# A change to a kernel

A Trainium2 kernel in Tile for eight cores. Each change is traced through the code before it is run; then its result is given, and at the end why.

## The inputs

From the reference program:

~~~python
D_MODEL = 2048
BATCH = 1
SEQ = 256
DEPTH = 1
PLE_DIM = 256
EPS = 1e-6
GM_CHUNK = 128
GM_GROUP_DIM = 128
GM_GROUPS = D_MODEL // 256
GM_WIDTH = GM_GROUPS * GM_GROUP_DIM
DN_HEAD_DIM = 128
DN_HEADS = D_MODEL // DN_HEAD_DIM
DN_WIDTH = DN_HEADS * DN_HEAD_DIM
DN_CONV = 4
DN_CHUNK = 64
D_FF = ((-(-(8 * D_MODEL) // 3) + 255) // 256) * 256
IN_SIZES = (2 * GM_WIDTH, 3 * DN_WIDTH, DN_WIDTH, DN_HEADS, DN_HEADS, 2 * D_MODEL)
IN_WIDTH = sum(IN_SIZES)
IN_SPLIT_POINTS = tuple(int(c) for c in np.cumsum(IN_SIZES)[:-1])
kernel_name = "hybrid_gmlp_gated_deltanet_block"
~~~

The reference program's inputs, by name, type and shape, before any split over the cores:

~~~text
x: bfloat16 [1, 256, 2048]
p: bfloat16 [1, 1, 256, 256]
norm_mix: bfloat16 [1, 2048]
w_in: bfloat16 [1, 2048, 14368]
gm_v_norm: bfloat16 [1, 1024]
gm_w_s: bfloat16 [1, 8, 128, 128]
gm_b_s: bfloat16 [1, 8, 128]
dn_conv_w: bfloat16 [1, 4, 6144]
dn_a_log: bfloat16 [1, 16]
dn_dt_bias: bfloat16 [1, 16]
dn_out_norm: bfloat16 [1, 128]
w_branch_a: bfloat16 [1, 1024, 2048]
w_branch_b: bfloat16 [1, 2048, 2048]
w_out: bfloat16 [1, 2048, 2048]
norm_ffn: bfloat16 [1, 2048]
w_gate_up: bfloat16 [1, 2048, 11264]
w_down: bfloat16 [1, 5632, 2048]
ple_norm: bfloat16 [1, 2048]
w_ple_gate: bfloat16 [1, 2048, 2048]
w_ple_proj: bfloat16 [1, 256, 2048]
norm_final: bfloat16 [2048]
~~~

## The kernel

This version passes the check below. Parts that the changes do not touch are left out, as marked.

~~~python
import numpy as np
import ml_dtypes
from concourse import mybir
import concourse.bass as bass
F16 = mybir.dt.float16
F32 = mybir.dt.float32
BF = mybir.dt.bfloat16
ACT = mybir.ActivationFunctionType
ALU = mybir.AluOpType
EPS = 1e-6
ALL = ("core_a", "core_b", "hbm")
GROUPS = [list(range(8))]
DFF = 5632
FC = DFF // 8
def input_shard_spec():
    return {
        "gm_v_norm": (None, ALL),
        "gm_w_s": (None, ALL, None, None),
        "gm_b_s": (None, ALL, None),
        "dn_a_log": (None, ALL),
        "dn_dt_bias": (None, ALL),
# ... lines 22 to 24 left out
        "norm_ffn": (None, ALL),
        "w_down": (None, ALL, None),
        "ple_norm": (None, ALL),
# ... lines 28 to 31 left out
def _constants():
    j = np.arange(128)[:, None]
    i = np.arange(128)[None, :]
    same = (j // 64) == (i // 64)
    f32 = [np.eye(128), (same & (j <= i)), same]
    f16 = [same & (j <= i), same & (j < i)]
# ... lines 38 to 46 stand in the diff
def kernel(tc, ins, outs):
    nc = tc.nc
    out = outs[0]
    pid = nc.partition_id()
    V, S, G, T = nc.vector, nc.scalar, nc.gpsimd, nc.tensor
    c32_np, c16_np = _constants()
    c32_d = nc.inline_tensor(c32_np)
    c16_d = nc.inline_tensor(c16_np)
    import contextlib
    es = contextlib.ExitStack()
# ... lines 57 to 65 stand in the diff
        stage_a = tc.sbuf_pool(name="stageA", bufs=1)
        PA = stage_a.__enter__()
        def ring(shape, dt, name):
            return WR.tile(shape, dt, name=name, tag="w")
        def x8(shape, dt, name):
# ... lines 71 to 73 left out
        def mm_ps(name):
            return MM.tile([128, 512], F32, name=name, tag="mm")
        def dn_ps(name, shape, dt=F32):
            return DN.tile(shape, dt, name=name, tag="dn")
        def tp_ps(name, shape, dt=F16):
            return TP.tile(shape, dt, name=name, tag="tp")
        w_in = ins["w_in"][0].rearrange("(k p) n -> p k n", p=128)
        x_d = ins["x"][0].rearrange("(t p) d -> p t d", p=128)
# ... lines 82 to 102 stand in the diff
            if len(bulk) >= 3:
                tc.add_manual_dep(
                    ins_.ins, bulk[-3].ins.name,
                    mybir.DependencyInfo(mybir.DependencyClass.Sync, mybir.DependencyReason.DATA),
                    reason="bulk loads in flight",
                )
            bulk.append(ins_)
        def wcols(name, base, n, split=2):
            t = ring([128, 16, n], BF, name)
            step = 16 // split
# ... lines 113 to 141 stand in the diff
        load(wba_a[:], ins["w_branch_a"][0].rearrange("(k p) n -> p k n", p=128))
        wba_b = ring([128, 16, 256], BF, "w_brb")
        wb_v = ins["w_branch_b"][0].rearrange("(k p) n -> p k n", p=128)
        for k in (0, 8):
            load(wba_b[:, k : k + 8, :], wb_v[:, k : k + 8, :])
        wout = ring([128, 16, 256], BF, "w_out")
        wo_v = ins["w_out"][0].rearrange("(k p) n -> p k n", p=128)
        for k in (0, 8):
            load(wout[:, k : k + 8, :], wo_v[:, k : k + 8, :])
        x_own = P.tile([128, 2, 256], BF, name="x_own")
        load(x_own[:], x_d[:, :, bass.ds(pid * 256, 256)])
        pT_in = P.tile([128, 2, 256], BF, name="p_sb")
        load(pT_in[:], ins["p"][0, 0].rearrange("(t p) d -> p t d", p=128))
        wpp = P.tile([128, 2, 256], BF, name="w_pp")
        load(wpp[:], ins["w_ple_proj"][0].rearrange("(k p) n -> p k n", p=128))
        gfin = P.tile([128, 256], BF, name="gfin")
        load(gfin[:], ins["norm_final"][:].unsqueeze(0).to_broadcast([128, 256]))
        wgu_v = ins["w_gate_up"][0].rearrange("(k p) n -> p k n", p=128)
        wgu = []
        for k in range(0, 16, 3):
            n = min(3, 16 - k)
            t_ = ring([128, n, 2, FC], BF, f"w_gu{k}")
            load(t_[:, :, 0, :], wgu_v[:, k : k + n, bass.ds(pid * FC, FC)])
            load(t_[:, :, 1, :], wgu_v[:, k : k + n, bass.ds(pid * FC + DFF, FC)])
            wgu.append(t_)
        wd_v = ins["w_down"][0]
        wd = [ring([128, 2, 2048], BF, f"w_d{q}") for q in range(3)]
# ... lines 169 to 171 left out
        wpg = ring([128, 16, 256], BF, "w_pg")
        wpg_v = ins["w_ple_gate"][0].rearrange("(k p) n -> p k n", p=128)
        for k in (0, 8):
            load(wpg[:, k : k + 8, :], wpg_v[:, k : k + 8, :])
        I32 = c32[:, 0:128]
        U32 = c32[:, 128:256]
# ... lines 178 to 185 stand in the diff
        idh = P.tile([128, 128], F16, name="idh")
        V.tensor_copy(idh[:], idb[:])
        onesb = P.tile([128, 128], BF, name="onesb")
# ... lines 189 to 198 stand in the diff
            t = W2.tile([128, n], F32, name="rs_t", tag=f"rs_t{n}")
            V.tensor_scalar(out=t[:], in0=ss, scalar1=1.0 / d, scalar2=EPS, op0=ALU.mult, op1=ALU.add)
# ... lines 201 to 215 stand in the diff
        for t in range(2):
            ss = W2.tile([128, 2], F32, name="xss", tag="xss")
            S.activation(xsj[:, t, :1024], x_sb[:, t, :1024], ACT.Square, accum_out=ss[:, 0:1])
            V.scalar_tensor_tensor(
                out=xsj[:, t, 1024:], in0=x_sb[:, t, 1024:], scalar=1.0, in1=x_sb[:, t, 1024:],
                op0=ALU.mult, op1=ALU.mult, accum_out=ss[:, 1:2],
            )
            st = W2.tile([128, 1], F32, name="xst", tag="xst")
            V.tensor_add(st[:], ss[:, 0:1], ss[:, 1:2])
# ... lines 225 to 231 stand in the diff
                    out=hT[:, kk : kk + 4, t * 128 : (t + 1) * 128], in0=ps[:, 0:4, :],
                    in1=g_mix[:, kk : kk + 4].unsqueeze(2).to_broadcast([128, 4, 128]), op=ALU.mult,
                )
                for k in range(4, 8):
                    S.activation(
                        hT[:, kk + k, t * 128 : (t + 1) * 128], ps[:, k, :], ACT.Copy,
                        scale=g_mix[:, kk + k : kk + k + 1],
                    )
        def proj_fm(w, c0, n=256):
            ps = mm_ps("pfm")
# ... lines 242 to 268 stand in the diff
                T.matmul(
                    pba[:, t, :], lhsT=hT[:, k, t * 128 : (t + 1) * 128], rhs=wba[:, k, :],
                    start=(k == 0), stop=(k == 15),
                )
        ba = PA.tile([128, 2, 4], F32, name="ba")
        V.tensor_copy(ba[:], pba[:])
        sm = lambda name: PA.tile([128, 2, 2], F32, name=name)
        beta = sm("beta")
# ... lines 277 to 292 stand in the diff
        )
        pg = dn_ps("pg", [128, 8])
# ... lines 295 to 320 stand in the diff
                out=dec[:, a, :], in0=growp[:, a, :], scalar1=gcs[:, a : a + 1], scalar2=0.0,
# ... lines 322 to 370 stand in the diff
        on = PA.tile([128, 4, 128], F16, name="on")
# ... lines 372 to 416 stand in the diff
                V.tensor_scalar(out=kbg[:, a, :], in0=ptk[:, h, :], scalar1=begc[:, a : a + 1], scalar2=None, op0=ALU.mult)
                S.activation(ktl[:, a, :], ptk[:, h, :], ACT.Copy, scale=etl[:, a : a + 1])
# ... lines 419 to 430 stand in the diff
                first = t == 0 and c == 0
# ... lines 432 to 438 stand in the diff
                for h in range(2):
                    a = 2 * t + h
                    T.matmul(po[r, h, :], lhsT=qkT[r, a, r], rhs=vn[r, a, :], start=True, stop=first)
                    if not first:
                        T.matmul(po[r, h, :], lhsT=qdT[:, h, t * 128 + c * 64 : t * 128 + c * 64 + 64], rhs=Sst[:, h, :], start=False, stop=True)
                if not (t == 1 and c == 1):
                    psn = dn_ps("psn", [128, 2, 128])
                    for h in range(2):
                        T.matmul(psn[:, h, :], lhsT=ktl[r, 2 * t + h, :], rhs=vn[r, 2 * t + h, :], start=True, stop=True)
                    if first:
                        V.tensor_copy(Sst[:], psn[:])
                    else:
                        for h in range(2):
                            V.scalar_tensor_tensor(
                                out=Sst[:, h, :], in0=Sst[:, h, :], scalar=egrow[:, 2 * t + h, c * 64 + 63 : c * 64 + 64],
                                in1=psn[:, h, :], op0=ALU.mult, op1=ALU.add,
                            )
            oss = W2.tile([128, 2], F32, name="oss", tag="oss")
# ... lines 457 to 463 stand in the diff
            for h in range(2):
                T.transpose(pto[:, h, :], on[:, 2 * t + h, :], idh[:])
            V.scalar_tensor_tensor(
# ... lines 467 to 496 stand in the diff
        vnorm = PA.tile([128, 2, 128], F16, name="vnorm")
        for t in range(2):
            V.tensor_scalar(out=vnorm[:, t, :], in0=gv[:, t, :], scalar1=rv[:, t : t + 1], scalar2=None, op0=ALU.mult)
        wst = PA.tile([128, 128], BF, name="wst")
        psw = tp_ps("psw", [128, 128], BF)
        T.transpose(psw[:], ws_sb[:], idb[:])
        causal = PA.tile([128, 128], BF, name="causal")
        V.memset(causal[:], 1.0)
        G.affine_select(out=causal[:], in_=causal[:], pattern=[[1, 128]], compare_op=ALU.is_ge, fill=0.0, base=0, channel_multiplier=-1)
        V.tensor_tensor(out=wst[:], in0=psw[:], in1=causal[:], op=ALU.mult)
        psv = dn_ps("psv", [128, 2, 128])
        for t in range(2):
            T.matmul(psv[:, t, :], lhsT=vnorm[:, t, :], rhs=wst[:], start=True, stop=True)
        ya = P.tile([128, 256], F16, name="ya")
        yat = PA.tile([128, 2, 128], F32, name="yat")
        V.scalar_tensor_tensor(
            out=yat[:], in0=psv[:], scalar=g_gmv, in1=bs_bc[:].unsqueeze(1).to_broadcast([128, 2, 128]),
            op0=ALU.mult, op1=ALU.add,
# ... lines 515 to 530 stand in the diff
            pst = tp_ps("pst", [128, 2, 128], BF)
            for k in range(2):
                T.transpose(pst[:, k, :], pT_in[:, t, k * 128 : (k + 1) * 128], idb[:])
            V.tensor_copy(pT[:, :, t * 128 : (t + 1) * 128], pst[:])
        pph = P.tile([128, 2, 256], F32, name="pph")
        for t in range(2):
            ps = mm_ps("pph_ps")
            for k in range(2):
                T.matmul(ps[:, :256], lhsT=pT[:, k, t * 128 : (t + 1) * 128], rhs=wpp[:, k, :], start=(k == 0), stop=(k == 1))
            S.mul(pph[:, t, :], ps[:, :256], 0.5)
# ... lines 541 to 547 stand in the diff
            for k in range(8):
                T.matmul(ps[:, :256], lhsT=wba_a[:, k, m * 128 : (m + 1) * 128], rhs=ya_all[:, k, :], start=(k == 0), stop=(k == 7))
            V.tensor_tensor(out=ma[:, m, :], in0=ps[:, :256], in1=gates[:, m, :], op=ALU.mult)
        stage_a.__exit__(None, None, None)
        PB = es.enter_context(tc.sbuf_pool(name="stageB", bufs=1, reuse_waits="tile"))
        mT = [P.tile([128, 2, 128], F16, name=f"mT{t}") for t in range(2)]
# ... lines 554 to 556 left out
        x1p = [P.tile([128, 129], F32, name=f"x1p{t}") for t in range(2)]
# ... lines 558 to 560 left out
        x2p = [P.tile([128, 129], F32, name=f"x2p{t}") for t in range(2)]
        x2_all_ = x8([128, 2, 8, 129], F32, "x2_all")
        x2_all = [x2_all_[:, t] for t in range(2)]
        x3p = [P.tile([128, 129], F32, name=f"x3p{t}") for t in range(2)]
# ... lines 565 to 567 left out
        fT = PB.tile([128, 2, 6, 128], F16, name="fT")
        def branch(t):
            sl = slice(t * 128, (t + 1) * 128)
            ps = mm_ps("pb")
# ... lines 572 to 577 left out
            tmp = W2.tile([128, 2, 128], F32, name="mtmp", tag="mtmp")
            V.tensor_tensor(out=tmp[:], in0=ps[:, :256].rearrange("p (m i) -> p m i", m=2), in1=gates[:, 2:4, sl], op=ALU.mult)
            V.tensor_tensor(out=mT[t][:], in0=tmp[:], in1=ma[:, :, sl], op=ALU.add)
            allgather(mT_all[t], mT[t][:], "R p h f -> S p R h f")
        def send_norm(src32, t, gcol, dst, dst_all):
            xh = W2.tile([128, 256], F16, name="xh", tag="xh")
            V.tensor_copy(xh[:], src32)
            jk = W2.tile([128, 256], BF, name="njunk", tag="njunk")
            S.activation(jk[:], src32, ACT.Square, accum_out=dst[t][:, 128:129])
            pt = tp_ps("ptn", [128, 2, 128])
            for m in range(2):
                T.transpose(pt[:, m, :], xh[:, m * 128 : (m + 1) * 128], idh[:])
            V.tensor_tensor(
                out=dst[t][:, 0:128].bitcast(F16).rearrange("p (m i) -> p m i", m=2), in0=pt[:],
                in1=gsc[:, gcol : gcol + 2].unsqueeze(2).to_broadcast([128, 2, 128]), op=ALU.mult,
            )
            allgather(dst_all[t], dst[t][:], "R p f -> S p R f")
        def recv_rstd(all_t, name, scale):
            ss = W2.tile([128, 1], F32, name="rss", tag="rss")
            V.tensor_reduce(out=ss[:], in_=all_t[:, :, 128], axis=mybir.AxisListType.X, op=ALU.add)
            r = rstd(ss[:], 1, 2048, name)
            r2 = P.tile([128, 1], F32, name=name + "s")
            V.tensor_scalar(out=r2[:], in0=r[:], scalar1=scale, scalar2=None, op0=ALU.mult)
            return r2
        def attn_out(t):
            ps = mm_ps("po_")
            for k in range(16):
                T.matmul(ps[:, :256], lhsT=mT_all[t][:, k // 2, k % 2, :], rhs=wout[:, k, :], start=(k == 0), stop=(k == 15))
            V.tensor_tensor(out=x1[:, t, :], in0=ps[:, :256], in1=x_own[:, t, :], op=ALU.add)
            send_norm(x1[:, t, :], t, 0, x1p, x1_all)
        def ffn_up(t):
            r = recv_rstd(x1_all[t], f"rf{t}", 16.0)
            pr = dn_ps("prb", [128, 128])
            T.matmul(pr[:], lhsT=r[:, 0:1].to_broadcast([128, 128]), rhs=I32, start=True, stop=True)
# ... lines 612 to 634 stand in the diff
                    ps = mm_ps("pd")
                    for m in range(6):
                        n = 128 if m < 5 else 64
                        wv_ = wd[m // 2][:n, m % 2, :].rearrange("p (s f) -> p s f", s=8)[:, q * 4 : q * 4 + 4, c * 128 : (c + 1) * 128]
                        T.matmul(ps[:].rearrange("p (s f) -> p s f", s=4), lhsT=fT[:n, t, m, :], rhs=wv_, start=(m == 0), stop=(m == 5))
                    dst = rsp[t][c][:, q * 4 : q * 4 + 4, :]
                    if q == 0:
                        S.copy(dst, ps[:].rearrange("p (s f) -> p s f", s=4))
                    else:
                        V.tensor_copy(dst, ps[:].rearrange("p (s f) -> p s f", s=4))
                alltoall(rs_all[t][c][:], rsp[t][c][:], "R p S f -> S p R f")
        def residual2(t):
            ps = dn_ps("prs", [128, 2, 128])
            for c in range(2):
                for r in range(8):
                    T.matmul(ps[:, c, :], lhsT=idh[:], rhs=rs_all[t][c][:, r, :], start=(r == 0), stop=(r == 7))
            V.tensor_tensor(out=x2[:, t, :], in0=ps[:].rearrange("p c f -> p (c f)"), in1=x1[:, t, :], op=ALU.add)
            send_norm(x2[:, t, :], t, 2, x2p, x2_all)
            G.tensor_tensor(out=x2[:, t, :], in0=x2[:, t, :], in1=pph[:, t, :], op=ALU.add)
        def ple(t):
            r = recv_rstd(x2_all[t], f"rp{t}", 8.0)
            ps = mm_ps("pple")
# ... lines 657 to 661 left out
            th = W2.tile([128, 256], F32, name="th", tag="th")
            S.activation(th[:], ps[:, :256], ACT.Tanh, scale=r[:, 0:1])
            V.tensor_tensor(out=th[:], in0=th[:], in1=pph[:, t, :], op=ALU.mult)
            V.tensor_tensor(out=th[:], in0=th[:], in1=x2[:, t, :], op=ALU.add)
            jk = W2.tile([128, 256], BF, name="fjunk", tag="njunk")
            S.activation(jk[:], th[:], ACT.Square, accum_out=x3p[t][:, 128:129])
            V.tensor_tensor(out=x3p[t][:, 0:128].bitcast(F16), in0=th[:], in1=gfs[:], op=ALU.mult)
            allgather(x3_all[t][:], x3p[t][:], "R p f -> S p R f")
        def finish(t):
            r = recv_rstd(x3_all[t][:], f"rz{t}", 64.0)
            ob = y4([128, 8, 256], BF, f"ob{t}")
            V.tensor_scalar(out=ob[:, 0:4, :], in0=x3_all[t][:, 0:4, 0:128].bitcast(F16), scalar1=r[:, 0:1], scalar2=None, op0=ALU.mult)
            S.activation(ob[:, 4:8, :], x3_all[t][:, 4:8, 0:128].bitcast(F16), ACT.Copy, scale=r[:, 0:1])
# ... lines 675 to 691 left out
~~~

## The check

Each version is built for the chip and then run in the instruction-level simulator with its race detector on. The run must end, and the outputs must be finite and agree with the reference within bounds. A version can fail by a data race, a semaphore race, a deadlock, NaN or inf, wrong values, a read of memory that it has not written, or a refusal by the build. The simulator fills memory that was never written with NaN and refuses most reads of bytes that still belong to an earlier tile. Tile gives a tile its slot at its first write; tiles of one tag take their slots in the order in which the code first writes them, while other ready work may be reordered; a deadlock over slots is found when the kernel is built.

## Change 1, to the kernel above

~~~diff
--- before.py
+++ after.py
@@ -38,9 +38,9 @@
     for b in (1, 2, 4, 8, 16, 32):
         blk = (j // (2 * b)) == (i // (2 * b))
         low = blk & (j % (2 * b) >= b) & (i % (2 * b) < b)
-        f16.append(-1.0 * low)
-    low0 = f16[2]
-    f16.append(low0.T)
+        f16.append(-1.0 * (low if b == 1 else low.T))
+        if b == 1:
+            f16.append(-1.0 * low.T)
     c32 = np.concatenate([np.asarray(t, np.float32) for t in f32], axis=1)
     c16 = np.concatenate([np.asarray(t, np.float16) for t in f16], axis=1)
     return np.ascontiguousarray(c32), np.ascontiguousarray(c16)
@@ -57,9 +57,9 @@
     with es:
         P = es.enter_context(tc.sbuf_pool(name="main", bufs=1))
         W2 = es.enter_context(tc.sbuf_pool(name="work2", bufs=2))
-        MM = es.enter_context(tc.psum_pool(name="mm", bufs=3))
-        DN = es.enter_context(tc.psum_pool(name="dn", bufs=3))
-        TP = es.enter_context(tc.psum_pool(name="tp", bufs=2))
+        MM = es.enter_context(tc.psum_pool(name="mm", bufs=2))
+        DN = es.enter_context(tc.psum_pool(name="dn", bufs=5))
+        TP = es.enter_context(tc.psum_pool(name="tp", bufs=1))
         WR = es.enter_context(tc.sbuf_pool(name="ring", bufs=10))
         X8 = es.enter_context(tc.sbuf_pool(name="x8", bufs=3))
         Y4 = es.enter_context(tc.sbuf_pool(name="y4", bufs=3))
@@ -82,21 +82,10 @@
         x_sb = x8([128, 2, 2048], BF, "x_sb")
         for t in range(2):
             nc.sync.dma_start(out=x_sb[:, t, :], in_=x_d[:, t, :])
-        NPRM = 46
-        prm = PA.tile([128, 128], BF, name="prm")
-        V.memset(prm[:], 0.0)
         nm = lambda a, r: a.rearrange("(r f) -> r f", f=128)
-        S.dma_start(out=prm[0:16, :], in_=nm(ins["norm_mix"][0], 16))
-        cw = ins["dn_conv_w"][0].rearrange("j (s c f) -> j s c f", s=3, f=128)
-        for j in range(4):
-            S.dma_start(
-                out=prm[16 + 6 * j : 22 + 6 * j, :],
-                in_=cw[j, :, bass.ds(pid * 2, 2), :],
-            )
-        S.dma_start(out=prm[40:42, :], in_=nm(ins["norm_ffn"][0], 2))
-        S.dma_start(out=prm[42:44, :], in_=nm(ins["ple_norm"][0], 2))
-        S.dma_start(out=prm[44:45, :], in_=nm(ins["gm_v_norm"][0], 1))
-        S.dma_start(out=prm[45:46, :], in_=nm(ins["dn_out_norm"][0], 1))
+        prma = PA.tile([16, 128], BF, name="prma")
+        nc.sync.dma_start(out=prma[:], in_=nm(ins["norm_mix"][0], 16))
+        prmb = PA.tile([30, 128], BF, name="prmb")
         bulk = []
         def load(dst, src):
             ins_ = nc.sync.dma_start(out=dst, in_=src)
@@ -113,29 +102,38 @@
             for k in range(0, 16, step):
                 load(t[:, k : k + step, :], w_in[:, k : k + step, bass.ds(pid * n + base, n)])
             return t
-        wk = wcols("wk", 4096, 256)
+        def small(dst, src):
+            nc.sync.dma_start(out=dst, in_=src)
+        wk = wcols("wk", 4096, 256, 4)
+        cw = ins["dn_conv_w"][0].rearrange("j (s f) -> (j s) f", s=3)
+        small(prmb[0:12, :], cw[:, bass.ds(pid * 256, 128)])
+        small(prmb[12:24, :], cw[:, bass.ds(pid * 256 + 128, 128)])
+        alog = PA.tile([128, 2], BF, name="alog")
+        dtb = PA.tile([128, 2], BF, name="dtb")
+        small(alog[:], ins["dn_a_log"][0:1, :].to_broadcast([128, 2]))
+        small(dtb[:], ins["dn_dt_bias"][0:1, :].to_broadcast([128, 2]))
         wba = PA.tile([128, 16, 4], BF, name="wba")
         load(wba[:, :, 0:2], w_in[:, :, bass.ds(pid * 2 + 10240, 2)])
         load(wba[:, :, 2:4], w_in[:, :, bass.ds(pid * 2 + 10256, 2)])
-        wq = wcols("wq", 2048, 256)
-        wv = wcols("wv", 6144, 256)
+        small(prmb[24:26, :], nm(ins["norm_ffn"][0], 2))
+        small(prmb[26:28, :], nm(ins["ple_norm"][0], 2))
+        small(prmb[28:29, :], nm(ins["gm_v_norm"][0], 1))
+        small(prmb[29:30, :], nm(ins["dn_out_norm"][0], 1))
         c32 = P.tile([128, 384], F32, name="c32")
         load(c32[:], c32_d[:])
         c16 = P.tile([128, 9 * 128], F16, name="c16")
         load(c16[:], c16_d[:])
-        alog = PA.tile([128, 2], BF, name="alog")
-        dtb = PA.tile([128, 2], BF, name="dtb")
-        S.dma_start(out=alog[:], in_=ins["dn_a_log"][0:1, :].to_broadcast([128, 2]))
-        S.dma_start(out=dtb[:], in_=ins["dn_dt_bias"][0:1, :].to_broadcast([128, 2]))
+        wq = wcols("wq", 2048, 256)
+        wv = wcols("wv", 6144, 256)
+        wz = wcols("wz", 8192, 256)
         wgm = ring([128, 16, 256], BF, "wgm")
         for base, o in ((1024, 0), (0, 128)):
             for k in (0, 8):
                 load(wgm[:, k : k + 8, o : o + 128], w_in[:, k : k + 8, bass.ds(pid * 128 + base, 128)])
         ws_sb = PA.tile([128, 128], BF, name="ws_sb")
-        S.dma_start(out=ws_sb[:], in_=ins["gm_w_s"][0, 0])
+        small(ws_sb[:], ins["gm_w_s"][0, 0])
         bs_bc = PA.tile([128, 128], BF, name="bs_bc")
-        S.dma_start(out=bs_bc[:], in_=ins["gm_b_s"][0].to_broadcast([128, 128]))
-        wz = wcols("wz", 8192, 256)
+        small(bs_bc[:], ins["gm_b_s"][0].to_broadcast([128, 128]))
         wga = wcols("wga", 10272, 256)
         wgb = wcols("wgb", 12320, 256)
         wba_a = ring([128, 8, 256], BF, "w_bra")
@@ -178,8 +176,8 @@
         B32 = c32[:, 256:384]
         m_incl = c16[:, 0:128]
         m_strict = c16[:, 128:256]
-        m_lvl = [c16[:, 256 + 128 * l : 384 + 128 * l] for l in range(6)]
-        m_lvl0T = c16[:, 1024:1152]
+        m_low0 = c16[:, 256:384]
+        m_lvlT = [c16[:, 384 + 128 * l : 512 + 128 * l] for l in range(6)]
         from concourse.masks import make_identity
         idb = P.tile([128, 128], BF, name="idb")
         make_identity(nc, idb[:])
@@ -189,10 +187,6 @@
         V.memset(onesb[:], 1.0)
         mhalf = P.tile([128, 16], F32, name="mhalf")
         V.memset(mhalf[:], -0.5)
-        epst = P.tile([128, 1], F32, name="epst")
-        V.memset(epst[:], EPS)
-        lnq = P.tile([128, 1], F32, name="lnq")
-        V.memset(lnq[:], float(-0.5 * np.log(128.0)))
         def bc(ap, n):
             return ap.to_broadcast([128, n])
         def rstd(ss, n, d, name):
@@ -201,15 +195,10 @@
             r = P.tile([128, n], F32, name=name)
             G.tensor_tensor(out=r[:], in0=t[:], in1=mhalf[:, :n], op=ALU.pow)
             return r
-        pps = tp_ps("pps", [128, 128], BF)
-        T.transpose(pps[:], prm[:], idb[:])
-        prmT = P.tile([128, NPRM], F32, name="prmT")
-        V.tensor_copy(prmT[:], pps[:, :NPRM])
-        g_mix = prmT[:, 0:16]
-        g_ffn = prmT[:, 40:42]
-        g_ple = prmT[:, 42:44]
-        g_gmv = prmT[:, 44:45]
-        g_dno = prmT[:, 45:46]
+        g_mix = P.tile([128, 16], F32, name="g_mix")
+        ppa = tp_ps("ppa", [128, 16], BF)
+        T.transpose(ppa[:], prma[:], idb[0:16, 0:16])
+        V.tensor_copy(g_mix[:], ppa[:])
         xs = x8([128, 2, 2048], F16, "xs")
         hT = x8([128, 16, 256], F16, "hT")
         xsj = xs[:].bitcast(BF)
@@ -225,7 +214,7 @@
             r = rstd(st[:], 1, 2048, f"xr{t}")
             V.tensor_scalar(out=xs[:, t, :], in0=x_sb[:, t, :], scalar1=r[:, 0:1], scalar2=None, op0=ALU.mult)
             for kk in range(0, 16, 8):
-                ps = tp_ps("xT", [128, 8, 128])
+                ps = dn_ps("xT", [128, 8, 128], F16)
                 for k in range(8):
                     T.transpose(ps[:, k, :], xs[:, t, (kk + k) * 128 : (kk + k + 1) * 128], idh[:])
                 V.tensor_tensor(
@@ -242,27 +231,61 @@
             for k in range(16):
                 T.matmul(ps[:, :n], lhsT=w[:, k, c0 : c0 + 128], rhs=hT[:, k, :], start=(k == 0), stop=(k == 15))
             return ps
+        def allgather(dst, src, pattern, stream=None):
+            with tc.collective(replica_groups=GROUPS, shared_outs=[dst], sems=1, stream=stream) as cc:
+                (recv,) = cc.sems
+                inc = cc.remote_dma_broadcast_einops(dst, src, remote_sem=recv, repeat=pattern)
+                cc.wait_inc(recv, inc, acquire=[dst])
+        def alltoall(dst, src, pattern, stream=None):
+            with tc.collective(replica_groups=GROUPS, shared_outs=[dst], sems=1, stream=stream) as cc:
+                (recv,) = cc.sems
+                inc = cc.remote_dma_broadcast_einops(dst, src, remote_sem=recv, rearrange=pattern)
+                cc.wait_inc(recv, inc, acquire=[dst])
+        prmT = P.tile([128, 30], F32, name="prmT")
+        ppb = tp_ps("ppb", [128, 30], BF)
+        T.transpose(ppb[:], prmb[:], idb[0:30, 0:30])
+        V.tensor_copy(prmT[:], ppb[:])
+        g_gmv = prmT[:, 28:29]
+        g_dno = prmT[:, 29:30]
         diag = PA.tile([128, 24, 128], BF, name="diag")
-        for q in range(24):
-            G.tensor_scalar(
-                out=diag[:, q, :], in0=idb[:], scalar1=prmT[:, 16 + q : 17 + q], scalar2=None, op0=ALU.mult
-            )
         pre = PA.tile([128, 6, 260], F16, name="pre")
         V.memset(pre[:, :, 0:3], 0.0)
         act6 = PA.tile([128, 6, 256], F16, name="act6")
-        def conv(sidx, h, w):
+        sq = PA.tile([128, 4, 256], BF, name="sq")
+        silu_i = []
+        def after(inst, other):
+            tc.add_manual_dep(
+                inst.ins, other.ins.name,
+                mybir.DependencyInfo(mybir.DependencyClass.NoSync, mybir.DependencyReason.DATA),
+                reason="activation table groups",
+            )
+        def conv_diag(sidx):
+            for h in range(2):
+                for j in range(4):
+                    q = h * 12 + j * 3 + sidx
+                    V.tensor_scalar(
+                        out=diag[:, q, :], in0=idb[:], scalar1=prmT[:, q : q + 1], scalar2=None, op0=ALU.mult
+                    )
+        def conv_in(sidx, h, w):
             ti = sidx * 2 + h
             ps = proj_fm(w, h * 128)
             V.tensor_copy(pre[:, ti, 3:259], ps[:, :256])
+        def conv(sidx, h):
+            ti = sidx * 2 + h
             pc = dn_ps("pconv", [128, 256])
             for j in range(4):
                 T.matmul(
-                    pc[:], lhsT=diag[:, j * 6 + ti, :], rhs=pre[:, ti, j : j + 256],
+                    pc[:], lhsT=diag[:, h * 12 + j * 3 + sidx, :], rhs=pre[:, ti, j : j + 256],
                     start=(j == 0), stop=(j == 3),
                 )
-            S.activation(act6[:, ti, :], pc[:], ACT.Silu)
-        conv(1, 0, wk)
-        conv(1, 1, wk)
+            si = S.activation(act6[:, ti, :], pc[:], ACT.Silu)
+            after(si, last_exp)
+            silu_i.append(si)
+            if sidx < 2:
+                V.tensor_tensor(out=sq[:, ti, :], in0=act6[:, ti, :], in1=act6[:, ti, :], op=ALU.mult)
+        conv_diag(1)
+        conv_in(1, 0, wk)
+        conv_in(1, 1, wk)
         pba = dn_ps("pba", [128, 2, 4])
         for t in range(2):
             for k in range(16):
@@ -277,16 +300,17 @@
         S.activation(beta[:], ba[:, :, 0:2], ACT.Exp, scale=-1.0)
         V.tensor_scalar_add(beta[:], beta[:], 1.0)
         V.reciprocal(beta[:], beta[:])
+        bflat = beta[:].rearrange("p t h -> p (t h)")
         zz, az, gg = sm("zz"), sm("az"), sm("gg")
         V.tensor_tensor(
             out=zz[:], in0=ba[:, :, 2:4], in1=dtb[:].unsqueeze(1).to_broadcast([128, 2, 2]), op=ALU.add
         )
-        S.activation(az[:], zz[:], ACT.Abs)
-        S.activation(az[:], az[:], ACT.Exp, scale=-1.0)
+        V.scalar_tensor_tensor(out=az[:], in0=zz[:], scalar=-1.0, in1=zz[:], op0=ALU.mult, op1=ALU.min)
+        S.activation(az[:], az[:], ACT.Exp)
+        ea = PA.tile([128, 2], F32, name="ea")
+        S.activation(ea[:], alog[:], ACT.Exp)
         S.activation(az[:], az[:], ACT.Ln, bias=1.0)
         V.scalar_tensor_tensor(out=zz[:], in0=zz[:], scalar=0.0, in1=az[:], op0=ALU.max, op1=ALU.add)
-        ea = PA.tile([128, 2], F32, name="ea")
-        S.activation(ea[:], alog[:], ACT.Exp)
         V.scalar_tensor_tensor(
             out=gg[:], in0=zz[:], scalar=-1.0, in1=ea[:].unsqueeze(1).to_broadcast([128, 2, 2]),
             op0=ALU.mult, op1=ALU.mult,
@@ -295,26 +319,11 @@
         ggf = gg[:].rearrange("p t h -> p (t h)")
         T.matmul(pg[:, 0:4], lhsT=U32, rhs=ggf, start=True, stop=True)
         T.matmul(pg[:, 4:8], lhsT=B32, rhs=ggf, start=True, stop=True)
+        growp = dn_ps("growp", [128, 4, 128])
+        for a in range(4):
+            T.matmul(growp[:, a, :], lhsT=ggf[:, a : a + 1].to_broadcast([128, 128]), rhs=U32, start=True, stop=True)
         gcs = PA.tile([128, 8], F32, name="gcs")
         V.tensor_copy(gcs[:], pg[:])
-        egc = PA.tile([128, 4], F32, name="egc")
-        S.activation(egc[:], gcs[:, 0:4], ACT.Exp)
-        begc = PA.tile([128, 4], F32, name="begc")
-        V.tensor_mul(begc[:], egc[:], beta[:].rearrange("p t h -> p (t h)"))
-        etl = PA.tile([128, 4], F32, name="etl")
-        V.tensor_sub(etl[:], gcs[:, 4:8], gcs[:, 0:4])
-        S.activation(etl[:], etl[:], ACT.Exp)
-        growp = dn_ps("growp", [128, 4, 128])
-        browp = dn_ps("browp", [128, 4, 128])
-        bflat = beta[:].rearrange("p t h -> p (t h)")
-        for a in range(4):
-            T.matmul(growp[:, a, :], lhsT=ggf[:, a : a + 1].to_broadcast([128, 128]), rhs=U32, start=True, stop=True)
-        for a in range(4):
-            T.matmul(browp[:, a, :], lhsT=bflat[:, a : a + 1].to_broadcast([128, 128]), rhs=I32, start=True, stop=True)
-        egrow = PA.tile([128, 4, 128], F32, name="egrow")
-        S.activation(egrow[:], growp[:], ACT.Exp)
-        brow = PA.tile([128, 4, 128], F32, name="brow")
-        S.copy(brow[:], browp[:])
         dec = PA.tile([128, 4, 128], F32, name="dec")
         for a in range(4):
             V.tensor_scalar(
@@ -322,49 +331,56 @@
                 op0=ALU.subtract, op1=ALU.min,
             )
         S.activation(dec[:], dec[:], ACT.Exp)
+        egc = PA.tile([128, 4], F32, name="egc")
+        S.activation(egc[:], gcs[:, 0:4], ACT.Exp)
+        begc = PA.tile([128, 4], F32, name="begc")
+        V.tensor_mul(begc[:], egc[:], bflat)
+        etl = PA.tile([128, 4], F32, name="etl")
+        V.tensor_sub(etl[:], gcs[:, 4:8], gcs[:, 0:4])
+        S.activation(etl[:], etl[:], ACT.Exp)
+        egrow = PA.tile([128, 4, 128], F32, name="egrow")
+        last_exp = S.activation(egrow[:], growp[:], ACT.Exp)
+        conv(1, 0)
+        conv(1, 1)
+        def l2(s, scale):
+            pn = dn_ps("pn", [128, 2, 2])
+            for t in range(2):
+                for h in range(2):
+                    T.matmul(pn[:, t, h : h + 1], lhsT=sq[:, 2 * s + h, t * 128 : (t + 1) * 128], rhs=onesb[:, 0:1], start=True, stop=True)
+            nt = PA.tile([128, 4], F32, name=f"nt{s}")
+            V.tensor_scalar(out=nt[:], in0=pn[:].rearrange("p t h -> p (t h)"), scalar1=EPS, scalar2=scale, op0=ALU.add, op1=ALU.mult)
+            r = PA.tile([128, 4], F32, name=f"rl{s}")
+            G.tensor_tensor(out=r[:], in0=nt[:], in1=mhalf[:, :4], op=ALU.pow)
+            return r
+        rk = l2(1, 1.0)
+        brk = PA.tile([128, 4], F32, name="brk")
+        V.tensor_mul(brk[:], bflat, rk[:])
+        V.tensor_mul(begc[:], begc[:], rk[:])
+        V.tensor_mul(etl[:], etl[:], rk[:])
         dec_i = PA.tile([128, 4, 128], F32, name="dec_i")
         dec_s = PA.tile([128, 4, 128], F32, name="dec_s")
-        G.tensor_tensor(out=dec_i[:], in0=dec[:], in1=m_incl.unsqueeze(1).to_broadcast([128, 4, 128]), op=ALU.mult)
-        G.tensor_tensor(out=dec_s[:], in0=dec[:], in1=m_strict.unsqueeze(1).to_broadcast([128, 4, 128]), op=ALU.mult)
-        conv(0, 0, wq)
-        conv(0, 1, wq)
-        conv(2, 0, wv)
-        conv(2, 1, wv)
-        sq = PA.tile([128, 4, 256], BF, name="sq")
-        G.tensor_tensor(out=sq[:, 2:4, :], in0=act6[:, 2:4, :], in1=act6[:, 2:4, :], op=ALU.mult)
-        G.tensor_tensor(out=sq[:, 0:2, :], in0=act6[:, 0:2, :], in1=act6[:, 0:2, :], op=ALU.mult)
-        qk = PA.tile([128, 4, 256], F16, name="qk")
-        rn = PA.tile([128, 4, 256], F32, name="rn")
-        for s in (1, 0):
-            pss = dn_ps("pss", [128, 512])
-            T.matmul(pss[:], lhsT=onesb[:], rhs=sq[:, 2 * s : 2 * s + 2, :].rearrange("p a t -> p (a t)"), start=True, stop=True)
-            rv = rn[:, 2 * s : 2 * s + 2, :].rearrange("p a t -> p (a t)")
-            S.activation(rv, pss[:], ACT.Ln, bias=epst[:, 0:1])
-            if s == 0:
-                S.activation(rv, rv, ACT.Exp, scale=-0.5, bias=lnq[:, 0:1])
-            else:
-                S.activation(rv, rv, ACT.Exp, scale=-0.5)
-            V.tensor_tensor(out=qk[:, 2 * s : 2 * s + 2, :], in0=act6[:, 2 * s : 2 * s + 2, :], in1=rn[:, 2 * s : 2 * s + 2, :], op=ALU.mult)
-        qdT = PA.tile([128, 2, 256], F16, name="qdT")
+        for a in range(4):
+            V.scalar_tensor_tensor(out=dec_s[:, a, :], in0=dec[:, a, :], scalar=rk[:, a : a + 1], in1=m_strict, op0=ALU.mult, op1=ALU.mult)
+        for a in range(4):
+            V.scalar_tensor_tensor(out=dec_i[:, a, :], in0=dec[:, a, :], scalar=rk[:, a : a + 1], in1=m_incl, op0=ALU.mult, op1=ALU.mult)
+        browp = dn_ps("browp", [128, 4, 128])
+        for a in range(4):
+            T.matmul(browp[:, a, :], lhsT=brk[:, a : a + 1].to_broadcast([128, 128]), rhs=I32, start=True, stop=True)
         kbT = PA.tile([128, 2, 256], F16, name="kbT")
         for h in range(2):
             V.tensor_tensor(
                 out=kbT[:, h, :].rearrange("p (t i) -> p t i", t=2),
-                in0=qk[:, 2 + h, :].rearrange("p (t i) -> p t i", t=2), in1=brow[:, h::2, :], op=ALU.mult,
-            )
-        for h in range(2):
-            G.tensor_tensor(
-                out=qdT[:, h, :].rearrange("p (t i) -> p t i", t=2),
-                in0=qk[:, h, :].rearrange("p (t i) -> p t i", t=2), in1=egrow[:, h::2, :], op=ALU.mult,
+                in0=act6[:, 2 + h, :].rearrange("p (t i) -> p t i", t=2), in1=browp[:, h::2, :], op=ALU.mult,
             )
         kbg = PA.tile([128, 4, 128], F16, name="kbg")
         ktl = PA.tile([128, 4, 128], F16, name="ktl")
         vb = PA.tile([128, 4, 128], F16, name="vb")
         Mt = PA.tile([128, 4, 128], F16, name="Mt")
+        Ml = [PA.tile([128, 4, 128], F16, name=f"Ml{l}") for l in range(5)]
         qkT = PA.tile([128, 4, 128], F16, name="qkT")
-        X = [PA.tile([128, 2, 2, 128], F16, name=f"X{i}") for i in range(2)]
-        Xt = [PA.tile([128, 2, 2, 128], F16, name=f"Xt{i}") for i in range(2)]
-        W1 = PA.tile([128, 2, 2, 128], F16, name="W1")
+        X = [[PA.tile([128, 128], F16, name=f"X{i}{a}") for a in range(4)] for i in range(2)]
+        Xt = [[PA.tile([128, 128], F16, name=f"Xt{i}{a}") for a in range(4)] for i in range(2)]
+        W1 = [PA.tile([128, 128], F16, name=f"W1{a}") for a in range(4)]
         nwT = PA.tile([128, 4, 128], F16, name="nwT")
         vn = PA.tile([128, 4, 128], F16, name="vn")
         Sst = PA.tile([128, 2, 128], F16, name="Sst")
@@ -372,45 +388,74 @@
         yb = [P.tile([128, 2, 128], F16, name=f"yb{t}") for t in range(2)]
         ya_all = y4([128, 8, 256], F16, "ya_all")
         yb_all = [y4([128, 8, 2, 128], F16, f"yb_all{t}") for t in range(2)]
-        def dn_tile(t):
+        for t in range(2):
             sl = slice(t * 128, (t + 1) * 128)
-            pm = dn_ps("pm", [128, 2, 128])
-            for h in range(2):
-                T.matmul(pm[:, h, :], lhsT=qk[:, 2 + h, sl], rhs=kbT[:, h, sl], start=True, stop=True)
-            V.tensor_tensor(out=Mt[:, 2 * t : 2 * t + 2, :], in0=pm[:], in1=dec_s[:, 2 * t : 2 * t + 2, :], op=ALU.mult)
-            ptm = tp_ps("ptm", [128, 2, 128])
-            for h in range(2):
-                T.transpose(ptm[:, h, :], Mt[:, 2 * t + h, :], idh[:])
-            idb2 = idh[:].unsqueeze(1).to_broadcast([128, 2, 128])
-            x0, x0t = X[0][:, t], Xt[0][:, t]
-            V.tensor_tensor(out=x0, in0=ptm[:], in1=m_lvl[0].unsqueeze(1).to_broadcast([128, 2, 128]), op=ALU.mult)
-            V.tensor_tensor(out=x0, in0=x0, in1=idb2, op=ALU.add)
-            G.tensor_tensor(out=x0t, in0=Mt[:, 2 * t : 2 * t + 2, :], in1=m_lvl0T.unsqueeze(1).to_broadcast([128, 2, 128]), op=ALU.mult)
-            G.tensor_tensor(out=x0t, in0=x0t, in1=idb2, op=ALU.add)
-            cur = 0
-            for l in range(1, 6):
-                xc, xtc = X[cur][:, t], Xt[cur][:, t]
-                xn, xtn = X[1 - cur][:, t], Xt[1 - cur][:, t]
-                pw = dn_ps("pw", [128, 2, 128])
-                for h in range(2):
-                    T.matmul(pw[:, h, :], lhsT=Mt[:, 2 * t + h, :], rhs=xc[:, h, :], start=True, stop=True)
-                V.tensor_tensor(out=W1[:, t], in0=pw[:], in1=m_lvl[l].unsqueeze(1).to_broadcast([128, 2, 128]), op=ALU.mult)
-                pxt = dn_ps("pxt", [128, 2, 128])
-                for h in range(2):
-                    T.matmul(pxt[:, h, :], lhsT=idh[:], rhs=xtc[:, h, :], start=True, stop=False)
-                    T.matmul(pxt[:, h, :], lhsT=W1[:, t, h, :], rhs=xtc[:, h, :], start=False, stop=True)
-                if l < 5:
-                    px = dn_ps("px", [128, 2, 128])
-                    for h in range(2):
-                        T.matmul(px[:, h, :], lhsT=idh[:], rhs=xc[:, h, :], start=True, stop=False)
-                        T.matmul(px[:, h, :], lhsT=xtc[:, h, :], rhs=W1[:, t, h, :], start=False, stop=True)
-                    S.copy(xn, px[:])
-                V.tensor_copy(xtn, pxt[:])
-                cur = 1 - cur
-            ti = Xt[cur][:, t]
+            for h in range(2):
+                a = 2 * t + h
+                pm = dn_ps("pm", [128, 128])
+                T.matmul(pm[:], lhsT=act6[:, 2 + h, sl], rhs=kbT[:, h, sl], start=True, stop=True)
+                V.tensor_tensor(out=Mt[:, a, :], in0=pm[:], in1=dec_s[:, a, :], op=ALU.mult)
+        for a in range(4):
+            ptm = tp_ps("ptm", [128, 128])
+            T.transpose(ptm[:], Mt[:, a, :], idh[:])
+            V.tensor_tensor(out=X[0][a][:], in0=ptm[:], in1=m_low0, op=ALU.mult)
+            V.tensor_tensor(out=X[0][a][:], in0=X[0][a][:], in1=idh[:], op=ALU.add)
+            G.tensor_tensor(out=Xt[0][a][:], in0=Mt[:, a, :], in1=m_lvlT[0], op=ALU.mult)
+            G.tensor_tensor(out=Xt[0][a][:], in0=Xt[0][a][:], in1=idh[:], op=ALU.add)
+        for l in range(5):
+            e = V if l < 2 else G
+            e.tensor_tensor(out=Ml[l][:], in0=Mt[:], in1=m_lvlT[l + 1].unsqueeze(1).to_broadcast([128, 4, 128]), op=ALU.mult)
+        conv_diag(0)
+        conv_diag(2)
+        def inv_level(l):
+            cur = l % 2
+            for a in range(4):
+                xc, xtc = X[cur][a], Xt[cur][a]
+                xn, xtn = X[1 - cur][a], Xt[1 - cur][a]
+                pw = dn_ps("pw", [128, 128])
+                T.matmul(pw[:], lhsT=Ml[l][:, a, :], rhs=xc[:], start=True, stop=True)
+                if a % 2:
+                    V.tensor_copy(W1[a][:], pw[:])
+                else:
+                    S.copy(W1[a][:], pw[:])
+                pxt = dn_ps("pxt", [128, 128])
+                T.matmul(pxt[:], lhsT=idh[:], rhs=xtc[:], start=True, stop=False)
+                T.matmul(pxt[:], lhsT=W1[a][:], rhs=xtc[:], start=False, stop=True)
+                if l < 4:
+                    px = dn_ps("px", [128, 128])
+                    T.matmul(px[:], lhsT=idh[:], rhs=xc[:], start=True, stop=False)
+                    T.matmul(px[:], lhsT=xtc[:], rhs=W1[a][:], start=False, stop=True)
+                    S.copy(xn[:], px[:])
+                V.tensor_copy(xtn[:], pxt[:])
+        for l in range(5):
+            inv_level(l)
+        Ti = Xt[1]
+        conv_in(0, 0, wq)
+        conv_in(0, 1, wq)
+        conv_in(2, 0, wv)
+        conv_in(2, 1, wv)
+        for s_ in (0, 2):
+            for h in range(2):
+                conv(s_, h)
+        rq = l2(0, 128.0)
+        rq2 = PA.tile([128, 4], F32, name="rq2")
+        V.tensor_mul(rq2[:], rq[:], rq[:])
+        qdT = PA.tile([128, 2, 256], F16, name="qdT")
+        for h in range(2):
+            V.tensor_tensor(
+                out=qdT[:, h, :].rearrange("p (t i) -> p t i", t=2),
+                in0=act6[:, h, :].rearrange("p (t i) -> p t i", t=2), in1=egrow[:, h::2, :], op=ALU.mult,
+            )
+        zs = PA.tile([128, 2, 256], F16, name="zs")
+        for h in range(2):
+            ps = proj_fm(wz, h * 128)
+            silu_i.append(S.activation(zs[:, h, :], ps[:, :256], ACT.Silu))
+            after(silu_i[-1], last_exp)
+        for t in range(2):
+            sl = slice(t * 128, (t + 1) * 128)
             ptk = tp_ps("ptk", [128, 4, 128])
             for h in range(2):
-                T.transpose(ptk[:, h, :], qk[:, 2 + h, sl], idh[:])
+                T.transpose(ptk[:, h, :], act6[:, 2 + h, sl], idh[:])
                 T.transpose(ptk[:, 2 + h, :], act6[:, 4 + h, sl], idh[:])
             for h in range(2):
                 a = 2 * t + h
@@ -419,12 +464,14 @@
                 S.activation(vb[:, a, :], ptk[:, 2 + h, :], ACT.Copy, scale=bflat[:, a : a + 1])
             pqk = dn_ps("pqk", [128, 2, 128])
             for h in range(2):
-                T.matmul(pqk[:, h, :], lhsT=qk[:, 2 + h, sl], rhs=qk[:, h, sl], start=True, stop=True)
+                T.matmul(pqk[:, h, :], lhsT=act6[:, 2 + h, sl], rhs=act6[:, h, sl], start=True, stop=True)
             V.tensor_tensor(out=qkT[:, 2 * t : 2 * t + 2, :], in0=pqk[:], in1=dec_i[:, 2 * t : 2 * t + 2, :], op=ALU.mult)
             pwt = dn_ps("pwt", [128, 2, 128])
             for h in range(2):
-                T.matmul(pwt[:, h, :], lhsT=kbg[:, 2 * t + h, :], rhs=ti[:, h, :], start=True, stop=True)
+                T.matmul(pwt[:, h, :], lhsT=kbg[:, 2 * t + h, :], rhs=Ti[2 * t + h][:], start=True, stop=True)
             V.tensor_scalar(out=nwT[:, 2 * t : 2 * t + 2, :], in0=pwt[:], scalar1=-1.0, scalar2=None, op0=ALU.mult)
+        def scan(t):
+            sl = slice(t * 128, (t + 1) * 128)
             po = dn_ps("po", [128, 2, 128])
             for c in range(2):
                 r = slice(c * 64, c * 64 + 64)
@@ -432,7 +479,7 @@
                 pv = dn_ps("pv", [128, 2, 128])
                 for h in range(2):
                     a = 2 * t + h
-                    T.matmul(pv[r, h, :], lhsT=ti[r, h, r], rhs=vb[r, a, :], start=True, stop=first)
+                    T.matmul(pv[r, h, :], lhsT=Ti[a][r, r], rhs=vb[r, a, :], start=True, stop=first)
                     if not first:
                         T.matmul(pv[r, h, :], lhsT=nwT[:, a, r], rhs=Sst[:, h, :], start=False, stop=True)
                 V.tensor_copy(vn[r, 2 * t : 2 * t + 2, :], pv[r])
@@ -457,7 +504,9 @@
             for h in range(2):
                 jk = W2.tile([128, 128], BF, name="ojunk", tag="ojunk")
                 S.activation(jk[:], po[:, h, :], ACT.Square, accum_out=oss[:, h : h + 1])
+            V.tensor_mul(oss[:], oss[:], rq2[:, 2 * t : 2 * t + 2])
             ro = rstd(oss[:], 2, 128, f"ro{t}")
+            V.tensor_mul(ro[:], ro[:], rq[:, 2 * t : 2 * t + 2])
             for h in range(2):
                 V.tensor_scalar(out=on[:, 2 * t + h, :], in0=po[:, h, :], scalar1=ro[:, h : h + 1], scalar2=None, op0=ALU.mult)
             pto = tp_ps("pto", [128, 2, 128])
@@ -467,30 +516,24 @@
                 out=yb[t][:], in0=pto[:], scalar=g_dno, in1=zs[:, :, sl], op0=ALU.mult, op1=ALU.mult
             )
             allgather(yb_all[t][:], yb[t][:], "R p h f -> S p R h f")
-        def allgather(dst, src, pattern, stream=None):
-            with tc.collective(replica_groups=GROUPS, shared_outs=[dst], sems=1, stream=stream) as cc:
-                (recv,) = cc.sems
-                inc = cc.remote_dma_broadcast_einops(dst, src, remote_sem=recv, repeat=pattern)
-                cc.wait_inc(recv, inc, acquire=[dst])
-        def alltoall(dst, src, pattern, stream=None):
-            with tc.collective(replica_groups=GROUPS, shared_outs=[dst], sems=1, stream=stream) as cc:
-                (recv,) = cc.sems
-                inc = cc.remote_dma_broadcast_einops(dst, src, remote_sem=recv, rearrange=pattern)
-                cc.wait_inc(recv, inc, acquire=[dst])
+        scan(0)
+        scan(1)
         gv = PA.tile([128, 2, 128], F32, name="gv")
         vss = P.tile([128, 2], F32, name="vss")
         for t in range(2):
             ps = mm_ps("pgv")
             for k in range(16):
                 T.matmul(ps[:, :128], lhsT=hT[:, k, t * 128 : (t + 1) * 128], rhs=wgm[:, k, 0:128], start=(k == 0), stop=(k == 15))
-            S.activation(gv[:, t, :], ps[:, :128], ACT.Gelu)
+            gi_ = S.activation(gv[:, t, :], ps[:, :128], ACT.Gelu)
+            after(gi_, silu_i[-1])
             jk = W2.tile([128, 128], BF, name="gjunk", tag="ojunk")
             S.activation(jk[:], gv[:, t, :], ACT.Square, accum_out=vss[:, t : t + 1])
         vss_all = P.tile([128, 8, 2], F32, name="vss_all")
         allgather(vss_all[:], vss[:], "R p f -> S p R f")
         uT = PA.tile([128, 256], F32, name="uT")
         ps = proj_fm(wgm, 128)
-        S.activation(uT[:], ps[:, :256], ACT.Gelu)
+        last_gelu = S.activation(uT[:], ps[:, :256], ACT.Gelu)
+        after(last_gelu, silu_i[-1])
         vst = P.tile([128, 2], F32, name="vst")
         V.tensor_reduce(out=vst[:], in_=vss_all[:].rearrange("p r t -> p t r"), axis=mybir.AxisListType.X, op=ALU.add)
         rv = rstd(vst[:], 2, 1024, "rv")
@@ -515,16 +558,11 @@
         )
         V.tensor_tensor(out=ya[:], in0=yat[:].rearrange("p t i -> p (t i)"), in1=uT[:], op=ALU.mult)
         allgather(ya_all[:], ya[:], "R p f -> S p R f")
-        zs = PA.tile([128, 2, 256], F16, name="zs")
-        for h in range(2):
-            ps = proj_fm(wz, h * 128)
-            S.activation(zs[:, h, :], ps[:, :256], ACT.Silu)
-        dn_tile(0)
-        dn_tile(1)
         gates = P.tile([128, 4, 256], F32, name="gates")
         for gi in range(4):
             ps = proj_fm(wga if gi < 2 else wgb, (gi % 2) * 128)
-            S.activation(gates[:, gi, :], ps[:, :256], ACT.Tanh, scale=0.5)
+            ti_ = S.activation(gates[:, gi, :], ps[:, :256], ACT.Tanh, scale=0.5)
+            after(ti_, last_gelu)
             G.tensor_scalar(out=gates[:, gi, :], in0=gates[:, gi, :], scalar1=0.5, scalar2=0.5, op0=ALU.mult, op1=ALU.add)
         pT = P.tile([128, 2, 256], BF, name="pT")
         for t in range(2):
@@ -541,7 +579,7 @@
         gfs = P.tile([128, 256], F32, name="gfs")
         S.mul(gfs[:], gfin[:], 1.0 / 64.0)
         gsc = P.tile([128, 4], F32, name="gsc")
-        S.mul(gsc[:], prmT[:, 40:44], 1.0 / 16.0)
+        S.mul(gsc[:], prmT[:, 24:28], 1.0 / 16.0)
         ma = P.tile([128, 2, 256], F32, name="ma")
         for m in range(2):
             ps = mm_ps("pa")
@@ -612,23 +650,30 @@
             rb = W2.tile([128, 128], F32, name="rb", tag="rb")
             S.copy(rb[:], pr[:])
             kt = lambda k: x1_all[t][:, k // 2, (k % 2) * 64 : (k % 2) * 64 + 64].bitcast(F16)
-            for m in range(6):
-                n = 128 if m < 5 else 64
+            for m in range(5):
                 ps = mm_ps("pgu")
                 for gi in range(2):
                     for k in range(16):
                         T.matmul(
-                            ps[:n, gi * 128 : (gi + 1) * 128], lhsT=wgu[k // 3][:, k % 3, gi, m * 128 : m * 128 + n], rhs=kt(k),
+                            ps[:, gi * 128 : (gi + 1) * 128], lhsT=wgu[k // 3][:, k % 3, gi, m * 128 : m * 128 + 128], rhs=kt(k),
                             start=(k == 0), stop=(k == 15),
                         )
                 gu = W2.tile([128, 2, 128], F32, name="gu", tag="gu")
                 V.tensor_tensor(
-                    out=gu[:n], in0=ps[:n, :256].rearrange("p (g i) -> p g i", g=2),
-                    in1=rb[:n].unsqueeze(1).to_broadcast([n, 2, 128]), op=ALU.mult,
+                    out=gu[:], in0=ps[:, :256].rearrange("p (g i) -> p g i", g=2),
+                    in1=rb[:].unsqueeze(1).to_broadcast([128, 2, 128]), op=ALU.mult,
                 )
                 sg = W2.tile([128, 128], F32, name="sg", tag="sg")
-                S.activation(sg[:n], gu[:n, 0, :], ACT.Silu)
-                G.tensor_tensor(out=fT[:n, t, m, :], in0=sg[:n], in1=gu[:n, 1, :], op=ALU.mult)
+                S.activation(sg[:], gu[:, 0, :], ACT.Silu)
+                G.tensor_tensor(out=fT[:, t, m, :], in0=sg[:], in1=gu[:, 1, :], op=ALU.mult)
+            ps = mm_ps("pgt")
+            for k in range(16):
+                T.matmul(ps[:, :128], lhsT=wgu[k // 3][:, k % 3, :, 640:704], rhs=kt(k), start=(k == 0), stop=(k == 15))
+            gu = W2.tile([128, 128], F32, name="gut", tag="gut")
+            V.tensor_tensor(out=gu[:], in0=ps[:, :128], in1=rb[:], op=ALU.mult)
+            sg = W2.tile([128, 128], F32, name="sg", tag="sg")
+            S.activation(sg[:64], gu[:64], ACT.Silu)
+            V.tensor_tensor(out=fT[:64, t, 5, :], in0=sg[:64], in1=gu[64:128], op=ALU.mult)
         def ffn_down(t):
             for c in range(2):
                 for q in range(2):
~~~

### Trace

1. The hunks in order.
- `_constants`: f16 blocks become incl, strict, -low(b=1), -low.T(b=1), then -low.T for b=2..32.
- PSUM pools: mm 2, dn 5, tp 1.
- Parameters: `prm` splits into `prma` [16,128] and `prmb` [30,128]; the small loads move to the sync queue; `wz` moves up in ring tag "w".
- Names: `m_low0`, `m_lvlT`; `epst` and `lnq` go; `g_mix` becomes a tile; `xT` moves to tag "dn".
- Convolution: `conv_diag`, `conv_in`, `conv`, squares on Vector, NoSync edges.
- Gate maths: `az` by min; `growp` earlier; `brow` gone; `rk`, `brk` folded in.
- Inversion per head with `Ml`; `scan(t)` split off; `rq`, `rq2` at the output.
- Gelu and gates come after the scans; `gsc` reads 24:28.
- FFN tail: gate and up share one 128-column matmul.

2. Does the mask table still fit? b=1 appends two blocks and b=2..32 append one each: 2+2+5 = 9, matching `c16` [128, 9*128]. `m_low0` is 256:384. `m_lvlT[0]` is 384:512 (b=1), and `m_lvlT[5]` is 1024:1152 (b=32). The indices agree.

3. PSUM banks: 2+5+1 = 8, each tile at most 2 KiB. `xT` is 8*128*2 = 2048 bytes and `growp` 4*128*4 = 2048. Can five dn slots lock up? At the gate stage `pg` and `growp` are live, and `pg` ends with the `gcs` copy. `growp` ends at `egrow`, which precedes `conv(1,0)`. An inversion step holds `pw`, `pxt`, `px`. A scan holds `po` plus one `pv` and one `psn`. The single tp slot always carries a tile whose readers depend on no later tp tile: `ptk` goes to `kbg`, `ktl`, `vb`; `pto` goes to `yb`. No cycle forms.

4. Parameter rows. `cw` is `(j s) f` with f=2048, so row j*3+s is uniform. Columns pid*256 and pid*256+128 are heads 0 and 1, in rows 0..11 and 12..23. `q = h * 12 + j * 3 + sidx`: first q=1 (h0,j0,s1), middle q=13 (h1,j0,s1), last q=23 (h1,j3,s2). `diag` is read with the same formula. Rows 24:28 are norm_ffn and ple_norm, read by `gsc`; 28 and 29 feed `g_gmv` and `g_dno`. Six writes cover all 30 rows. The bf16 transposes write 16 and 30 columns, both even, so the Trainium skill's pairing of 2-byte PSUM transpose outputs ("PSUM — Partial Sum Buffer") zeroes nothing needed. The `idb[0:30, 0:30]` identity matches 30 input partitions.

5. Ring order: wk, wq, wv, wz, wgm, wga, wgb, w_bra, w_brb, w_out are ten tiles for ten slots. The next, `w_gu0`, waits for a release on the sync queue. All small loads, `x_own`, `pT_in`, `wpp` and `gfin` stand ahead of it, so `wk` can be consumed. `wgm`'s readers now stand behind the scans in the code, and the scans' inputs are loaded already. No load needed for a release stands behind the blocked one. Lines 169 to 171 are not shown.

6. Do the NoSync edges close a loop? `after(si, last_exp)`: `last_exp` is assigned at `egrow`, before the first `conv` call. Gelu follows `silu_i[-1]`, which is `zs` h=1, and Tanh follows `last_gelu`. Every edge points to an instruction traced earlier, so none is circular.

7. `az`: (zz * -1) min zz = -|zz|, then Exp, then Ln with bias 1. Same softplus as before.

8. Normalisation of k. `pn[:, t, h]` flattens to a = 2t+h. For s=1 the squares are `sq[:, 2..3]`, written by `conv(1, h)` where `sidx < 2`. `kbT` holds k_i*beta_i*rk_i, since `browp[:, h::2]` picks a=h and h+2. `dec_s` supplies rk_j on partition j, so `Mt` equals the old product. `begc` and `etl` carry rk, so raw `ptk` gives normalised `kbg` and `ktl`. `kbT` has one PSUM input only. Each `pn` column is a single start matmul, so clearing the written bits loses no sum.

9. Normalisation of q. `rq` = ((ss+EPS)*128)^-0.5, the old lnq scale. `qkT` and `qdT` keep q raw, so `po` is the true output over rq per token. `oss` times `rq2` restores the sum of squares before EPS; `ro` times `rq` then scales `po`. Slices 2t:2t+2 match. The state `Sst` contains no q. The order of factors holds.

10. Inversion. Formerly W1 = mask(M X); now (masked M) X. X at level l is block diagonal with blocks of size b, and the mask is constant over such b-blocks, so both are equal. `lhsT=Ml[l][:, a, :]` transposes back, giving -low∘M times X. `Ml[0]` uses `m_lvlT[1]`, b=2, and `Ml[4]` uses b=32. Parity: l=0 reads buffer 0 and writes 1; l=1 writes 0; l=4 reads 0 and writes `Xt[1]`. `px` is skipped at l=4 only, and `Ti = Xt[1]`. Correct. Each `pxt` pair is start then add in its own bank.

11. `scan`: `zs` is written before, `qdT` before, `Ti[a][r, r]` with `vb[r, a, :]` at partitions 0 or 64 for both operands. `yb_all` is now first written before `ya_all`; three tiles in three slots cause no wait. All cores issue the collectives in the same order.

12. Space: stage A gains `Ml` 5 KiB and loses `qk` 2, `rn` 4 and `brow` 2 KiB. work2 gains `gut`, 2*512 bytes. The full total cannot be formed, and the net in stage A falls.

13. FFN tail. `lhsT=wgu[k // 3][:, k % 3, :, 640:704]` is [128,2,64], 128 columns: gate to partitions 0..63, up to 64..127. k=0 uses tile 0 row 0, k=7 tile 2 row 1, k=15 tile 5 row 0, which has n=1. Columns 640..703 end at FC=704. `rb` rows are all equal. The free-dimension steps 704 and 1 are small.

14. `V.tensor_tensor(out=fT[:64, t, 5, :], in0=sg[:64], in1=gu[64:128])` has two SBUF inputs starting in quadrants 0 and 2. Can it hang? The Trainium skill ("VectorE: DVE Perf Modes") describes a hang when a later, unheld instruction's second read shares a quadrant. Tile makes such later instructions wait, and this is not in a critical section or a staggered loop. The same page says the compiler back end refuses `tensor_tensor` with unlike SBUF start partitions, NCC_IBIR297. Whether this build applies that test is not settled by the printed code; the layer's own hazard handling implies such instructions do get emitted. This stays open as a build risk. The values are right: silu(gate)*up, lanes 0..63 against 64..127, and `ffn_down` reads `fT[:64]` for m=5.

15. Weighing. Arithmetic, masks, slots and edges close. The riskiest new access is the two-quadrant read of `gu[64:128]` beside `sg[:64]`. Data correctness closes by the `[:, k % 3, :, 640:704]` column order, the hang by the scheduler's added waits. The forecast is a pass, with a refusal by the build as the only substantial alternative.

Verdict before the run: it passes the check (chance of passing: 70 in 100).

### Result

The version was refused by the build.

~~~text
AssertionError: matmul: the stationary operand (lhsT) lowers to [[4224, 128], [704, 2], [1, 64]], which must be a [K, M] pattern with exactly one free dimension (got 3 dims including the partition dim); slice or rearrange lhsT so its free dims merge (the compiler back end: "RHS AP can only have one free dimension")
~~~

## Trying a fix

The build refuses this matmul, because its stationary operand lowers to two free dimensions. The pattern is `wgu[k // 3][:, k % 3, :, 640:704]`: a partition row holds 3 * 2 * 704 = 4224 elements, and `[704, 2], [1, 64]` are the gate and up tails, 640 columns apart after the first tail ends. They cannot merge. The change set this off with the shared matmul of `pgt`; before it, each stationary slice took one `gi` and one unit-step run. The other printed `lhsT` slices each keep one free dimension. A repair can make the two tails adjacent in SBUF. Storing gate 0..703, up tail, then up 0..639 does so and keeps the single 128-column matmul, where two 64-column chains would undo the sharing. The `pgu` slices then need up to start at 768.

~~~diff
--- before.py
+++ after.py
@@ -159,7 +159,8 @@
         for k in range(0, 16, 3):
             n = min(3, 16 - k)
-            t_ = ring([128, n, 2, FC], BF, f"w_gu{k}")
-            load(t_[:, :, 0, :], wgu_v[:, k : k + n, bass.ds(pid * FC, FC)])
-            load(t_[:, :, 1, :], wgu_v[:, k : k + n, bass.ds(pid * FC + DFF, FC)])
+            t_ = ring([128, n, 2 * FC], BF, f"w_gu{k}")
+            load(t_[:, :, 0:704], wgu_v[:, k : k + n, bass.ds(pid * FC, FC)])
+            load(t_[:, :, 704:768], wgu_v[:, k : k + n, bass.ds(pid * FC + DFF + 640, 64)])
+            load(t_[:, :, 768:1408], wgu_v[:, k : k + n, bass.ds(pid * FC + DFF, 640)])
             wgu.append(t_)
         wd_v = ins["w_down"][0]
@@ -656,5 +657,5 @@
                     for k in range(16):
                         T.matmul(
-                            ps[:, gi * 128 : (gi + 1) * 128], lhsT=wgu[k // 3][:, k % 3, gi, m * 128 : m * 128 + 128], rhs=kt(k),
+                            ps[:, gi * 128 : (gi + 1) * 128], lhsT=wgu[k // 3][:, k % 3, gi * 768 + m * 128 : gi * 768 + m * 128 + 128], rhs=kt(k),
                             start=(k == 0), stop=(k == 15),
                         )
@@ -669,5 +670,5 @@
             ps = mm_ps("pgt")
             for k in range(16):
-                T.matmul(ps[:, :128], lhsT=wgu[k // 3][:, k % 3, :, 640:704], rhs=kt(k), start=(k == 0), stop=(k == 15))
+                T.matmul(ps[:, :128], lhsT=wgu[k // 3][:, k % 3, 640:768], rhs=kt(k), start=(k == 0), stop=(k == 15))
             gu = W2.tile([128, 128], F32, name="gut", tag="gut")
             V.tensor_tensor(out=gu[:], in0=ps[:, :128], in1=rb[:], op=ALU.mult)
~~~

The tail slice 640:768 is one unit-step run: gate on output partitions 0..63, up on 64..127. The three loads cover 704 + 64 + 640 = 1408 elements, the old tile size, so slots and space stay equal; six more loads join the same queue behind the same slot waits. Main slices end at 640 and 1408. The remaining risk is a hidden second refusal, chiefly `sg[:64]` beside `gu[64:128]` with unlike start partitions. Chance of passing: 70 in 100.

The patched version passed the check.

The run confirms that the rearranged `wgu` tile builds and gives right values; it was not run on a chip. The patch cures the fault and keeps the shared 128-column matmul. It gives up the plain gate/up layout: each tile takes three loads in place of two, all in the `bulk` chain. Two 64-column chains into `ps[:64]` and `ps[64:128]` were another place to mend. The run also shows that the check accepts `sg[:64]` beside `gu[64:128]`.

## Why change 1 failed

The deciding rule comes from the message: outside the DoubleRow modes, which take a 3D pattern, a stationary operand must lower to a [K, M] pattern with exactly one free dimension, once the dimensions that can merge have merged, even where its columns number only 128. In the version before the change, each matmul took one `gi` and `m * 128 : m * 128 + n`, a single run, so the gap between the gate and up tails never stood inside one operand.

On a chip. The build refuses this version, so no program exists and nothing reaches a chip.

The trace in hindsight. Step 13 held the fault. It described `[128,2,64]`, counted "128 columns", and closed with "The free-dimension steps 704 and 1 are small". Step size was tested; the number of free dimensions that `lhsT` may have was not. It was assumed that any pattern of 128 elements can be stationary.

Step 14 spent its care on `in0=sg[:64], in1=gu[64:128]` and left a refusal open for a different reason, NCC_IBIR297. The patched version keeps that line and passes, so the build of this check does not refuse it. Step 15 then closed data correctness by column order, without testing operand legality.

To carry over. When a change fuses two matmuls by widening `lhsT` over an extra dimension, write out its lowered [step, count] pairs and check that the free dimensions merge into one; here a step of 704 against a run of 64 does not.
